# A change to a kernel

A Trainium2 kernel in raw Bass. Each change is traced through the code before it is run; then its result is given, and at the end why.

## The inputs

From the reference program:

~~~python
D_MODEL = 1024
BATCH = 1
SEQ = 512
DEPTH = 2
DEC_BATCH = 8
DEC_SEQ = 8
PAST_LEN = 512
PAGE_SIZE = 128
N_HEADS = 16
HEAD_DIM = D_MODEL // N_HEADS
N_A_LAYERS = DEPTH // 2
N_B_LAYERS = DEPTH - N_A_LAYERS
CONV_A_WIDTH = 31
FFN_CONV_WIDTH = 3
D_FF = ((8 * D_MODEL // 3 + 255) // 256) * 256
Q_BLOCK = 128
EPS = 1e-6
SB_BIAS_INIT = -7.0
kernel_name = 'yoco_conformer_stickbreak_decoder_step'
_drawn_inputs = setup_inputs
def setup_inputs(seed: int = 0) -> dict:
    key = jax.random.key(seed)
    ks = iter(jax.random.split(key, 40))
    def nrm(shape, scale):
        return jax.random.normal(next(ks), shape, jnp.float32) * scale
    def gain(shape):
        return 1.0 + nrm(shape, 0.05)
    n_pages = PAST_LEN // PAGE_SIZE
    n_used = DEC_BATCH * n_pages
    n_phys = n_used + n_used // 4
    page_table = jax.random.permutation(next(ks), n_phys)[:n_used].reshape(DEC_BATCH, n_pages).astype(jnp.int32)
    hd = N_HEADS * HEAD_DIM
    return {
        'x_prompt': nrm((BATCH, SEQ, D_MODEL), 1.0),
        'x_sample': nrm((DEC_BATCH, DEC_SEQ, D_MODEL), 1.0),
        'c_prompt': nrm((BATCH, D_MODEL), 1.0),
        'c_sample': nrm((DEC_BATCH, D_MODEL), 1.0),
        'state_conv_a': nrm((N_A_LAYERS, DEC_BATCH, CONV_A_WIDTH - 1, D_MODEL), 0.5),
        'state_ffn_conv': nrm((DEPTH, DEC_BATCH, FFN_CONV_WIDTH - 1, D_FF), 1.0),
        'cache_k': nrm((n_phys, PAGE_SIZE, N_HEADS, HEAD_DIM), 1.0),
        'cache_v': nrm((n_phys, PAGE_SIZE, N_HEADS, HEAD_DIM), 1.0),
        'page_table': page_table,
        'w_ada': nrm((DEPTH, D_MODEL, 6 * D_MODEL), D_MODEL ** -0.5),
        'b_ada': nrm((DEPTH, 6 * D_MODEL), 0.02),
        'g_pre_mix': gain((DEPTH, D_MODEL)),
        'g_post_mix': gain((DEPTH, D_MODEL)),
        'g_pre_ffn': gain((DEPTH, D_MODEL)),
        'g_post_ffn': gain((DEPTH, D_MODEL)),
        'w_a_in': nrm((N_A_LAYERS, D_MODEL, 2 * D_MODEL), D_MODEL ** -0.5),
        'w_a_dw': nrm((N_A_LAYERS, CONV_A_WIDTH, D_MODEL), CONV_A_WIDTH ** -0.5),
        'b_a_dw': nrm((N_A_LAYERS, D_MODEL), 0.02),
        'ln_a_g': gain((N_A_LAYERS, D_MODEL)),
        'ln_a_b': nrm((N_A_LAYERS, D_MODEL), 0.02),
        'w_a_out': nrm((N_A_LAYERS, D_MODEL, D_MODEL), D_MODEL ** -0.5),
        'g_kv': gain((D_MODEL,)),
        'w_kv': nrm((D_MODEL, 2 * hd), D_MODEL ** -0.5),
        'w_q': nrm((N_B_LAYERS, D_MODEL, hd), 0.5 * D_MODEL ** -0.5),
        'w_o': nrm((N_B_LAYERS, hd, D_MODEL), hd ** -0.5),
        'b_sb': SB_BIAS_INIT + nrm((N_B_LAYERS, N_HEADS), 0.1),
        'w_ffn_up': nrm((DEPTH, D_MODEL, 2 * D_FF), D_MODEL ** -0.5),
        'w_ffn_dw': nrm((DEPTH, FFN_CONV_WIDTH, D_FF), FFN_CONV_WIDTH ** -0.5),
        'b_ffn_dw': nrm((DEPTH, D_FF), 0.02),
        'w_ffn_down': nrm((DEPTH, D_FF, D_MODEL), D_FF ** -0.5),
    }
def setup_inputs(seed=0):
    import zlib
    import numpy as np
    out = dict(_drawn_inputs(seed))
    spreads = {}
    factors = {'ln_a_b': 3.499, 'b_ffn_dw': 5.696}
    for name, (base, spread) in spreads.items():
        noise = np.random.default_rng([zlib.crc32(name.encode()), seed]).standard_normal(out[name].shape)
        drawn = base * np.exp(spread * noise) if base else spread * noise
        out[name] = __import__('jax').numpy.asarray(drawn.astype(out[name].dtype))
    for name, factor in factors.items():
        out[name] = (out[name] * factor).astype(out[name].dtype)
    return out
~~~

## The kernel

This version passes the check below. Parts that the changes do not touch are left out, as marked.

~~~python
from collections import namedtuple
from contextlib import ExitStack
import numpy as np
import concourse.bass as bass
from concourse import mybir
F32 = mybir.dt.float32
F32R = mybir.dt.float32r
BF16 = mybir.dt.bfloat16
I32 = mybir.dt.int32
ALU = mybir.AluOpType
ACT = mybir.ActivationFunctionType
P = 128
D = 1024
C = D // P
TP = 512
NS, TS = 8, 8
TT = TP + NS * TS
HALF = TT // 2
# ... lines 19 to 21 left out
FF = 2816
FC = FF // P
FH = FC // 2
# ... lines 25 to 47 left out
PIECES = 2 * C
# ... lines 49 to 54 left out
X_LOADS = 4
RING = 3
# ... lines 57 to 79 left out
def _blocks_in_order():
# ... lines 81 to 93 left out
    up, down = list(range(C)), list(range(C))[::-1]
# ... lines 95 to 106 left out
FIRST, FINAL = {}, {}
for _b, _bl in enumerate(BLOCKS):
    FIRST.setdefault((_bl.phase, _bl.layer, _bl.half), _b)
    FINAL[_bl.phase, _bl.layer, _bl.half] = _b
V0, K1, Q0, Q1, O0 = (FIRST[k] for k in (("v", 0, None), ("k", 0, 1), ("q", 0, 0), ("q", 0, 1), ("o", 0, 0)))
UP0, UP1 = FIRST["up", 0, 0], FIRST["up", 1, 0]
V_EARLY = 4
# ... lines 114 to 116 left out
    at = {}
# ... lines 118 to 125 left out
        elif not kept and key not in held:
# ... lines 127 to 136 left out
LOAD, LOAD_FIRST, SLOT, PRIOR = _loads()
# ... lines 138 to 142 left out
SLOT[KEY_SLOT_LOAD] = C + 1
def _banks():
    bank, free, drained = [], [], []
# ... lines 146 to 175 left out
NORM_STEPS = [(0, n, None) for n in FIRST_CHUNKS]
# ... lines 177 to 181 left out
STEP = {key: o for o, key in enumerate(NORM_STEPS)}
# ... lines 183 to 196 left out
CHAINS = [_chain(0, 0, 2, "a_out", 0, True), _chain(0, 1, 2, "a_out", 0, False)._replace(y_stat=0),
          _chain(1, 0, 3, "down", 0, False), _chain(1, 1, 3, "down", 0, True),
          _chain(2, 0, 5, "o", 0, True), _chain(2, 1, 5, "o", 0, False)._replace(y_stat=0),
          _chain(3, 0, None, "down", 1, False), _chain(3, 1, None, "down", 1, False)]
# ... lines 201 to 203 left out
STATS = [(c, what) for c, ch in enumerate(CHAINS) for what in (("y", "x") if ch.norm is not None else ("y",))]
STAT_AT = {key: n for n, key in enumerate(STATS)}
SILU_AT = {2: (0,), 3: (1,), 4: (2, 3), 5: (4, 5), 6: (6, 7, 8)}
RS_OF = {(ch.norm, ch.half): STAT_AT[c, "x"] + 1 for c, ch in enumerate(CHAINS) if ch.norm is not None}
RS_OF.update({(4, h): RS_OF[3, h] for h in range(2)})
EDGES = [layer * (2 + 2 * FC) + 2 + (2 * i + 2 if h else 0) for layer in range(DEPTH) for h in range(2) for i in range(FC)]
LAST_DOWN = {(0, 1): FINAL["down", 0, 0], (1, 0): FINAL["down", 0, 1], (1, 1): FINAL["down", 1, 0]}
def spread_steps(b):
    made, rounded, low = [], [], []
    for ch in CHAINS:
        if ch.norm is None or ch.tight:
            continue
# ... lines 216 to 218 left out
        for out, at in ((made, k), (rounded, k - 1), (low, k - 2)):
# ... lines 220 to 222 left out
def query_steps(b):
    made, split = [], []
    for h, start in ((0, K1), (1, Q0)):
# ... lines 226 to 236 left out
def trunk_kernel(nc, x_in, c_in, par_in, b_sb_in, w_ada, w_k8, w_down, state_a, state_f,
                 cache_kt, cache_v, page_table, y_out, conv_a_p, conv_a_s, ffn_tails, k_out, v_out):
    with ExitStack() as ctx:
        cursor = [16512]
        def place(name, shape, dtype=F32, at=None):
            size = int(np.prod(shape[1:])) * (2 if dtype == BF16 else 4)
            size = (size + 31) // 32 * 32
            here = cursor[0] if at is None else at[0]
            if at is None:
                cursor[0] += size
            else:
                at[0] += size
                assert at[0] <= at[1], (name, at)
            return nc.alloc_sbuf_tensor_at(name, shape, dtype, offset=here)
        def region(size):
            start = cursor[0]
            cursor[0] += size
            return lambda skip=0: [start + skip, start + size]
        def sem(name):
            return ctx.enter_context(nc.semaphore(name))
        x = place("x", [P, C, TT])
        raw_off = cursor[0]
        raw = [place(f"raw{s}", [P, FH * P]) for s in range(RING)]
        w_off = cursor[0]
        w_hi = [place(f"w_hi{s}", [P, FH * P], F32R) for s in range(RING)]
        w_lo = [place(f"w_lo{s}", [P, FH * P], F32R) for s in range(RING)]
# ... lines 263 to 268 stand in the diff
        bsb_row = place("bsb_row", [P, 1])
        one_row = place("one_row", [1, 64])
        mod = place("mod", [P, DEPTH, MODS, NB])
        a_mod = [place(f"a_mod{j}", [P, C, NB]) for j in range(2)]
# ... lines 273 to 276 left out
        ident = place("ident", [P, P], BF16)
        mask = place("mask", [P, P], BF16)
        mask_new = place("mask_new", [P, NS * TS], BF16)
        eps_col = place("eps_col", [P, 1])
        rs = place("rs", [P, TT])
        pages = place("pages", [1, NS * PAGES], I32)
        four_diag = place("four_diag", [P, ADA_TILES, NB])
        y_off = cursor[0]
        y = place("y", [P, C, TT])
        tri_at = [y_off, y_off + C * TT * 4]
        tri_f = place("tri_f", [P, P], at=tri_at)
        neg_ones_f = place("neg_ones_f", [P, P], at=tri_at)
        q_t = place("q_t", [P, PAIRS, TT], at=[y_off, y_off + C * TT * 4])
        wide = region(2 * FC * HALF * 4)
        at = wide()
        for n in range(RING, C + 1):
            w_hi.append(place(f"w_hi{n}", [P, C * P], F32R, at=at))
            w_lo.append(place(f"w_lo{n}", [P, C * P], F32R, at=at))
        act_hi = place("act_hi", [P, FC, HALF], F32R, at := wide())
        act_lo = place("act_lo", [P, FC, HALF], F32R, at)
        u_p = place("u_p", [P, C, WA - 1 + TP], at=(at := wide()))
        diag = place("diag", [P, DIAG_TILE, P], at=at)
        tap_sum = place("tap_sum", [P, TP], at=at)
        first_at = wide()
        ada_u = [place(f"ada_u{j}", [P, C * P], at=first_at) for j in range(6)]
        assert at[0] <= first_at[0]
        at[0] = first_at[0]
        u_s = place("u_s", [P, C, NS, WA - 1 + TS], at=at)
        ada_w = [place(f"ada_w{s}", [P, C * P], at=at) for s in range(ADA_RING)]
        last_at = [y_off + 2 * P * 4 * 2, y_off + C * TT * 4]
        ada_first = ada_w + ada_u
        ada_first += [place(f"ada_y{j}", [P, C * P], at=last_at) for j in range(4)]
        ada_first += [place(f"ada_s{j}", [P, C * P], at=[o, o + C * P * 4])
                      for j, o in enumerate((w_off + 2 * FH * P * 4, w_off + 5 * FH * P * 4))]
        ada_own = [place(f"ada_h{j}", [P, C * P], at=[h_off + j * C * P * 4, h_off + (j + 1) * C * P * 4])
                   for j in range(len(OWN_TILE))]
        ident_sum = place("ident_sum", [P, P], at=[h_off, h_off + P * P * 4])
        ada_again = [place(f"ada_g{j}", [P, C * P], at=[h_off + o, h_off + o + C * P * 4])
                     for j, (o, _) in enumerate(AGAIN_AT)]
        diag_more = place("diag_more", [P, PE_TAPS[-1] - DIAG_TILE, P], at=[h_off + 7 * C * P * 4, h_off + 9 * C * P * 4])
        k_t = place("k_t", [P, PAIRS, TT], at=(at := wide()))
# ... lines 318 to 323 stand in the diff
        y_sum = [place(f"y_sum{h}", [P, HALF], at=at) for h in range(2)]
        x_sq = place("x_sq", [P, 2, HALF], at=at)
        x_sum = place("x_sum", [P, 2, HALF], at=at)
        hn = [place(f"hn{j}", [P, HALF], at=at) for j in range(HN)]
        hn_s = place("hn_s", [P, C, NS * TS], at=at)
        shared = at[0] - temp()[0]
        s_prod = place("s_prod", [P, NS, TS, WA], at=temp())
        h_first = place("h_first", [P, 2, TP], at=temp())
        tap_prod = [place(f"tap_prod{j}", [P, TP], at=temp(NS * TS * WA * 4 + j * TP * 4)) for j in range(PRODS - 1)]
        c_raw = place("c_raw", [P, C, NB], at=temp())
        sq = place("sq", [P, 2, TT], at=temp(4 * HALF * 4))
        sig = place("sig", [P, TT], at=(at := temp(shared)))
        odd_taps = place("odd_taps", [P, TP], at=at)
        mod_t = place("mod_t", [P, 4 * P], at=at)
        c_act = place("c_act", [P, C, 32], at=at)
        tap_prod.append(place(f"tap_prod{PRODS - 1}", [P, TP], at=list(at)))
        sq_ln = [place("sq_ln0", [P, TT], at=temp(shared)), place("sq_ln1", [P, TT], at=at)]
        x_first = place("x_first", [P, TT], at=temp(shared))
        g_pad = [place(f"g_pad{j}", [P, WF - 1 + HALF], at=(at if j else (at := temp(shared)))) for j in range(2)]
        g_seq = [place(f"g_seq{j}", [P, NS, WF - 1 + TS], at=at) for j in range(2)]
        x_sq_spare = place("x_sq_spare", [P, 2, HALF], at=list(at))
        cv = place("cv", [P, HALF], at=at)
        val = place("val", [P, HALF], at=at)
        ge = place("ge", [P, HALF], at=at)
        prod = place("prod", [P, HALF], at=at)
        tails = place("tails", [P, FC, (1 + NS) * 2], at=at)
        f_state = place("f_state", [P, FC, NS * 2], at=at)
        at = [att_from, temp()[1]]
# ... lines 352 to 359 left out
        sp_new = place("sp_new", [P, PAIRS, NS * TS], at=at)
        key_at = at[0]
        k_page = [place(f"k_page{t}", [P, PAIRS * PAGE], at=at) for t in range(2)]
        w_hi.append(place(f"w_hi{C + 1}", [P, C * P], F32R, at=[key_at, key_at + C * P * 4]))
        w_lo.append(place(f"w_lo{C + 1}", [P, C * P], F32R, at=[key_at + C * P * 4, key_at + 2 * C * P * 4]))
# ... lines 365 to 368 left out
        at = behind_raw(0)
        ident_f = place("ident_f", [P, P], at=at)
        att_st = place("att_st", [P, PAIRS, 2, TS], at=at)
        sp_st = place("sp_st", [P, PAIRS, 2, TS], at=at)
        o_seq = place("o_seq", [P, 2 * P], at=behind_raw(1))
        q_seq = place("q_seq", [P, PAIRS, 4 * TS], at=behind_raw(2))
        s_one, s_two = ((RING_SLOT[O_LOAD] + n) % RING for n in (1, 2))
        k_page += [place(f"k_page{2 + t}", [P, PAIRS * PAGE], at=ring_at(raw_off, (O_LOAD + 2 * t) % RING)) for t in range(2)]
        v_page = [place(f"v_page{t}", [P, D], at=ring_at(w_off, n))
                  for t, n in enumerate((s_one, s_two, RING + s_one, RING + s_two))]
        ps = ctx.enter_context(nc.psum_tensor("ps", [P, 8, 512], F32))
# ... lines 380 to 386 left out
        def seq(ap):
            return ap.rearrange("p (s t) -> p s t", s=NS)
        def seq_all(tile):
            return tile[:, :, TP:TT].rearrange("p c (s t) -> p c s t", s=NS)
        def by_seq(ap):
            return ap.unsqueeze(3).to_broadcast([P, C, NS, TS])
# ... lines 393 to 398 left out
        w_in = [sem(f"w_in{s}") for s in range(RING)]
        s_hi, s_lo, gemm_done = sem("w_hi_made"), sem("w_lo_made"), sem("block_multiplied")
# ... lines 401 to 420 left out
        hn_made, hn_seq, silu_made, h_hi_ready, h_ready = (
            sem(n) for n in ("hn_made", "hn_seq_step", "silu_made", "h_hi_ready", "h_ready"))
        taps, conv_seq, conv_centred, pads_ready = (
            sem(n) for n in ("taps_added", "seq_taps_added", "conv_centred", "pads_zeroed"))
        cv_tap, conv_done, gelu_done = sem("cv_tap"), sem("conv_done"), sem("gelu_done")
        edge_put, tail_saved = sem("gate_edge_put"), sem("tail_saved")
        prod_done, act_hi_done, act_ready = sem("prod_done"), sem("act_hi_done"), sem("act_ready")
# ... lines 428 to 434 stand in the diff
        z_done, exped, capped, lned, sp_done, suffixed, att_done, av_done = (
            sem(n) for n in ("z_done", "exp_done", "exp_capped", "ln_done", "softplus_done", "suffix_added",
                             "att_done", "av_done"))
        sp_hi_done, sp_lo_done = sem("softplus_hi"), sem("softplus_lo")
# ... lines 439 to 450 left out
        def v_bank(half, t):
            return ((6, 7, 0, 1, 2), (4, 5, 6, 7, 0))[half][t]
# ... lines 453 to 456 left out
        def gate_number(bl):
            return (2 * bl.layer + bl.half) * FC + bl.unit // 2
# ... lines 459 to 464 left out
        def _(sp):
            for j in range(X_LOADS):
                pair = slice(C // X_LOADS * j, C // X_LOADS * (j + 1))
                sp.dma_start(x[:, pair, :], x_in[:, pair, :]).then_inc(s_x[j], 16)
            def ada_piece(n):
# ... lines 470 to 472 left out
                if n in OWN_TILE or n in OWN_AGAIN:
# ... lines 474 to 477 left out
                    else:
                        sp.wait_ge(gemm_done, 2 * C)
# ... lines 480 to 484 left out
            def weights(n):
                bl = BLOCKS[LOAD_FIRST[n]]
                src = w_down if bl.phase == "down" else w_k8
                if n >= RING:
                    sp.wait_ge(s_lo, n - RING + 1)
                sp.dma_start(raw[n % RING][:, 0:bl.k * P], src[bl.row]).then_inc(w_in[n % RING], 16)
# ... lines 491 to 520 left out
            sp.wait_ge(k_used, NS)
# ... lines 522 to 535 left out
        def _(pe):
            flat = ps[:].rearrange("p b c -> p (b c)")
            def bank_wait(b):
                for kind, k, count in FREE[b]:
                    pe.wait_ge((pair_free if kind == "pair" else bank_free)[k], count)
            def norm_wait(norm, kb, h):
                pe.wait_ge(h_ready, STEP[norm, kb, h] + 1)
            def both_halves(b, kbs=range(C)):
                s = SLOT[LOAD[b]]
                if 0 in kbs:
                    pe.wait_ge(s_lo, LOAD[b] + 1)
# ... lines 547 to 553 left out
                if C - 1 in kbs:
                    mm.then_inc(gemm_done, 1)
            def one_half(b, ready=None, kbs=None):
                bl, s = BLOCKS[b], SLOT[LOAD[b]]
                lo, hi = half_cols(bl.half)
                down = bl.phase == "down"
                kbs = range(bl.k) if kbs is None else kbs
                if 0 in kbs:
                    pe.wait_ge(s_lo, LOAD[b] + 1)
# ... lines 563 to 574 left out
                if bl.k - 1 in kbs:
                    mm.then_inc(gemm_done, 1)
# ... lines 577 to 598 left out
            def ada_piece(n):
                kb, h = n % PIECES // 2, n % 2
# ... lines 601 to 665 left out
            for q in range(QUARTERS):
                pe.wait_ge(first_seq_low, q + 1)
                for kb in (q, q + C // 2):
                    norm_wait(0, kb, None)
# ... lines 670 to 701 left out
            def square_sum(h, p):
                pe.wait_ge(sq_ready, h * (C // 2) + p + 1)
                pair = two(sq_ln[p % 2][:])
                for j in range(2):
                    mm = pe.matmul(ps[:, 2 * STAT + h, 0:HALF], lhsT=mean_w[:], rhs=pair[:, j, :],
# ... lines 707 to 720 left out
            def next_block(b):
                bl = BLOCKS[b]
                ready = None
                if bl.phase in ("a_out", "k", "q") and bl.pos == 0:
                    ready = lambda kb: norm_wait(NORM_OF[bl.phase], kb, bl.half)
                elif bl.phase == "up" and bl.pos == 0:
                    ready = lambda kb: norm_wait(5 if bl.layer else 2, kb, bl.half)
                elif bl.phase == "down" and bl.pos == 0:
                    ready = lambda kb: pe.wait_ge(act_ready, (2 * bl.layer + bl.half) * FC + bl.part * FH + kb + 1)
                before = [c for c, ch in enumerate(CHAINS) if ch.norm in (2, 5) and not ch.half and b - ch.ended == ch.x_stat + 1]
# ... lines 731 to 737 left out
            for kb in range(C):
                norm_wait(1, kb, 0)
                for b in range(2 * C, 2 * C + RING):
                    one_half(b, kbs=(kb,))
                if kb % 2 == 0:
                    square_sum(1, kb // 2)
                else:
                    late_pieces(2)
            def up_pair(b):
                bl = BLOCKS[b]
                for kb in range(C):
                    norm_wait(5 if bl.layer else 2, kb, bl.half)
                    one_half(b, kbs=(kb,))
                    if kb == C - 1:
                        y_stat(4 * bl.layer + 1)
                    one_half(b + 1, kbs=(kb,))
                chain_stats(b)
                chain_stats(b + 1)
            for b in range(2 * C + RING, V0):
                if b in (UP0, UP0 + 1):
                    if b == UP0:
                        up_pair(b)
                    continue
                if b == 2 * C + 3:
                    turn_group(GROUPS - 2)
                elif b == 2 * C + 7:
# ... lines 764 to 767 left out
            def v_block(n, tiles):
                b = V0 + n
                pe.wait_ge(s_lo, LOAD[b] + 1)
                for j in range(2):
                    kb = 2 * (n % 4) + j
# ... lines 773 to 787 stand in the diff
                    x_stat(3)
            for b in range(V0 - 4, V0):
                pe.wait_ge(bank_free[BANK[b]], DRAINED[b])
            pe.wait_ge(rs_ready, STAT_AT[3, "x"] + 1)
            for n in range(V_EARLY):
# ... lines 793 to 804 stand in the diff
                if i > 0:
                    pe.wait_ge(att_done, 2 * i)
                for c in range(4):
                    at, n = chunk_cols(c)
                    for j in range(2):
                        r, b0 = slice(HD * j, HD * j + HD), 3 * j * 512
# ... lines 811 to 813 left out
                for j in range(2):
                    b0 = 3 * j * 512
                    for c in range(4):
                        at, n = chunk_cols(c)
                        mm = pe.matmul(flat[:, b0 + at:b0 + at + P], lhsT=ident[:], rhs=mask[:],
                                       start=False, stop=True, skip_group_check=True)
                    mm.then_inc(z_done, 1)
            def suffix_part(j, i, low):
                b0, part = 3 * j * 512, (sp_lo if low else sp_hi)[j]
                pe.wait_ge(sp_lo_done if low else sp_hi_done, 2 * i + (j + 1))
                for c in range(4):
                    at, n = chunk_cols(c)
                    pe.matmul(flat[:, b0 + at:b0 + at + n], lhsT=tri_r[:], rhs=part[:, at:at + n],
                              start=False, stop=True, skip_group_check=True)
                for c in range(3):
                    at = chunk_cols(c)[0]
                    for c2 in range(c + 1, 4):
                        at2, n2 = chunk_cols(c2)
                        mm = pe.matmul(flat[:, b0 + at + (c2 - c) * P:b0 + at + (c2 - c) * P + n2],
                                       lhsT=neg_ones_r[:], rhs=part[:, at2:at2 + n2],
# ... lines 834 to 836 left out
            def av_pair(i):
# ... lines 838 to 840 left out
                for c in range(4):
                    at, n = chunk_cols(c)
                    for j in range(2):
                        mm = pe.matmul(ps[HD * j:HD * j + HD, 6, c * P:TP],
                                       lhsT=v_n[:, c, i * P + HD * j:i * P + HD * j + HD],
# ... lines 846 to 869 left out
                pe.wait_ge(seq_later, PAGES * (i + 1))
                mm = pe.matmul(ps[:, 7, :], lhsT=neg_ones_r[:].bitcast(F32), rhs=z_seq[:], start=False, stop=True,
                               skip_group_check=True)
                mm.then_inc(seq_suffixed, 1)
# ... lines 874 to 880 stand in the diff
                        pe.wait_ge(v_in[c], 16 * i + 16)
                    for j in range(4):
                        w = (att_s[:, c * P:(c + 1) * P] if c < PAGES else staged)[:, 32 * j:32 * j + 32]
                        v = (v_page[c] if c < PAGES else v_n[:, 4])[:, 256 * j:256 * j + 256]
# ... lines 885 to 887 left out
            def turn_output(i):
                pe.wait_ge(seq_o_copied, i + 1)
                columns = ident_f[:].rearrange("p (j a b) -> p j a b", a=2, b=2 * TS)
# ... lines 891 to 894 left out
            def new_scores():
                for b in (Q1 + C - 2, Q1 + C - 1):
                    pe.wait_ge(bank_free[BANK[b]], DRAINED[b])
                for p in range(PAIRS):
                    for j in range(2):
                        r = slice(HD * j, HD * j + HD)
                        mm = pe.matmul(ps[r, 7, p * 64:(p + 1) * 64], lhsT=k_t[r, p, TP:TT], rhs=q_t[r, p, TP:TT],
# ... lines 902 to 904 left out
                for j in range(2):
                    r = slice(HD * j, HD * j + HD)
# ... lines 907 to 909 left out
                for j in range(2):
                    r = slice(HD * j, HD * j + HD)
                    mm = pe.matmul(ps[r, 7, :], lhsT=ident[0:64, 0:64],
# ... lines 913 to 915 left out
            def new_suffix():
                pe.wait_ge(new_step, 6)
                for j in range(2):
                    r = slice(HD * j, HD * j + HD)
# ... lines 920 to 923 left out
            for n in range(C):
                next_block(Q1 + n)
                if n == 1:
                    pe.wait_ge(buffers_free, 1)
                    pe.wait_ge(v_act, 6)
                    pe.wait_ge(v_dve, 4)
# ... lines 930 to 932 left out
                elif n in (4, 5):
# ... lines 934 to 976 left out
            for b in range(O0 + 1, len(BLOCKS)):
                if b == O0 + C:
                    pe.wait_ge(seq_bank_free, NS)
# ... lines 980 to 994 left out
        def _(act):
# ... lines 996 to 1000 left out
            def split(n):
                s, cols = n % RING, BLOCKS[LOAD_FIRST[n]].k * P
                act.wait_ge(w_in[s], 16 * (n // RING) + 16)
# ... lines 1004 to 1010 left out
                if PRIOR[n] >= 0:
                    act.wait_ge(gemm_done, PRIOR[n] + 1)
                act.activation(w_hi[SLOT[n]][:, 0:cols], raw[s][:, 0:cols], ACT.Copy).then_inc(s_hi, 1)
# ... lines 1014 to 1017 left out
            def h_step(norm, n, h):
# ... lines 1019 to 1024 left out
                if norm == 4:
                    act.wait_ge(gemm_done, Q0 if h else K1)
                if n is None:
                    act.activation(h_hi[:, :, TP:TT], hn_s[:], ACT.Copy).then_inc(h_hi_ready, 1)
                    return
                lo, hi = half_cols(h) if norm == 3 else prompt_cols(h)
                if norm == 3:
                    act.activation(h_hi[:, n, lo:hi], hn[o % HN][:, 0:hi - lo], ACT.Copy).then_inc(h_hi_ready, 1)
# ... lines 1033 to 1041 left out
            def silu_hi(n, h):
# ... lines 1043 to 1045 left out
                act.activation(h_hi[:, n, lo:hi], hn[o % HN][:], ACT.Copy).then_inc(h_hi_ready, 1)
            def first_seq_round(q):
                act.wait_ge(first_seq_made, q + 1)
                act.activation(pair_of(h_hi, q)[:, :, TP:TT], pair_of(hn_s, q), ACT.Copy).then_inc(first_seq_hi, 1)
# ... lines 1050 to 1055 left out
            def copy_group(g):
                act.wait_ge(ada_done, PIECES * (g + 1))
                act.wait_ge(mod_turned, g)
                act.activation(mod_t[:], ps[:, 7 if g == GROUPS - 1 else 6, :], ACT.Copy).then_inc(mod_copied, 1)
# ... lines 1060 to 1103 left out
            for i in range(C):
                act.wait_ge(gemm_done, 2 * i + 1)
# ... lines 1106 to 1120 left out
                if i == C - 1:
                    act.wait_ge(gemm_done, 2 * C)
# ... lines 1123 to 1200 left out
            def drain_y(b):
# ... lines 1202 to 1207 left out
                act.wait_ge(gemm_done, b + 1)
# ... lines 1209 to 1213 left out
                ins = act.activation(y[:, n, lo:hi], bank[:, 0:hi - lo], ACT.Copy, scale=g_mod[r % 2][:, n, 0:1])
                if bl.half:
                    ins = act.activation(y[:, n, TP:TT], bank[:, HP:HALF], ACT.Copy)
                ins.then_inc(bank_free[BANK[b]], 1)
            def drain_gate(b):
                bl, g = BLOCKS[b], gate_number(BLOCKS[b])
                f, bank = bl.layer * FC + bl.unit // 2, ps[:, BANK[b], 0:HALF]
                act.wait_ge(gemm_done, b + 1)
                if g >= 2:
                    act.wait_ge(conv_done, g - 1)
                    act.wait_ge(tail_saved, g - 1)
                if bl.half == 0:
                    act.activation(g_pad[g % 2][:, 2:2 + HALF], bank, ACT.Copy)
                else:
                    act.activation(g_pad[g % 2][:, 2:2 + HP], bank[:, 0:HP], ACT.Copy)
                    act.activation(g_seq[g % 2][:, :, 2:2 + TS], seq(bank[:, HP:HALF]), ACT.Copy)
# ... lines 1230 to 1233 left out
            def drain_value(b):
                g = gate_number(BLOCKS[b])
                act.wait_ge(gemm_done, b + 1)
                if g > 0:
                    act.wait_ge(prod_done, g)
                act.activation(val[:], ps[:, BANK[b], 0:HALF], ACT.Copy).then_inc(bank_free[BANK[b]], 1)
                act.wait_ge(conv_done, g + 1)
                act.activation(ge[:], cv[:], ACT.Gelu_apprx_tanh).then_inc(gelu_done, 1)
            def gated_hi(b):
                bl, g = BLOCKS[b], gate_number(BLOCKS[b])
                act.wait_ge(prod_done, g + 1)
                if bl.unit == 1 and bl.half + bl.layer:
                    act.wait_ge(gemm_done, LAST_DOWN[bl.layer, bl.half] + 1)
                if g == 0:
                    act.wait_ge(conv_stored, 32)
                if g == 2 * FC:
                    act.wait_ge(kv_stored, 48)
                act.activation(act_hi[:, bl.unit // 2, :], prod[:], ACT.Copy).then_inc(act_hi_done, 1)
            def after_block(b):
                bl = BLOCKS[b]
                if bl.phase in ("a_out", "o") or (bl.phase == "down" and bl.part == 1):
                    drain_y(b)
                elif bl.phase == "up" and bl.unit % 2 == 0:
                    drain_gate(b)
                elif bl.phase == "up":
                    drain_value(b)
                elif bl.phase == "k":
                    lo, hi = half_cols(bl.half)
                    act.wait_ge(gemm_done, b + 1)
                    act.activation(k_t[:, bl.unit, lo:hi], ps[:, BANK[b], 0:HALF], ACT.Copy).then_inc(bank_free[BANK[b]], 1)
                elif bl.phase == "v" and bl.unit % 4 == 3:
# ... lines 1265 to 1273 stand in the diff
                    act.activation(q_t[:, bl.unit, lo:hi], ps[:, BANK[b], 0:HALF], ACT.Copy, scale=HD ** -0.5)\
                        .then_inc(bank_free[BANK[b]], 1)
                for norm, n, h in query_steps(b)[1]:
                    h_step(norm, n, h)
# ... lines 1278 to 1293 left out
            def softplus_hi(j, i):
# ... lines 1295 to 1297 left out
                act.activation(sp_hi[j][:], att[j][:], ACT.Copy).then_inc(sp_hi_done, 1)
# ... lines 1299 to 1315 left out
            for n in range(C):
# ... lines 1317 to 1321 left out
                elif n == 2:
                    ln(0, 0)
                    ln(1, 0)
                elif n == 3:
                    softplus_hi(0, 0)
                    softplus_hi(1, 0)
                elif n > 4 and n < 7:
# ... lines 1329 to 1338 left out
            act.wait_ge(bias_row, 1)
# ... lines 1340 to 1365 left out
            act.wait_ge(k_used, NS)
            split(KEY_SLOT_LOAD)
            seq_weights(PAIRS - 1)
            act.wait_ge(seq_av, NS)
# ... lines 1370 to 1379 left out
        def _(dve):
# ... lines 1381 to 1406 left out
            def norm_make(norm, n, h):
# ... lines 1408 to 1424 left out
                if o >= HN:
                    dve.wait_ge(h_ready, o - HN + 1)
# ... lines 1427 to 1433 left out
            def norm_low(norm, n, h):
                o = STEP[norm, n, h]
                dve.wait_ge(h_hi_ready, o + 1)
                if n is None:
                    dve.tensor_tensor(h_lo[:, :, TP:TT], hn_s[:], h_hi[:, :, TP:TT].bitcast(F32), ALU.subtract)\
                        .then_inc(h_ready, 1)
# ... lines 1440 to 1442 left out
                if norm in (1, 3):
                    dve.tensor_tensor(out, src, high, ALU.subtract).then_inc(h_ready, 1)
                else:
                    layer, at = SHIFT[norm]
                    dve.scalar_tensor_tensor(out=out, in0=src, scalar=mod[:, layer, at + n, 0:1], in1=high,
                                             op0=ALU.add, op1=ALU.subtract).then_inc(h_ready, 1)
# ... lines 1449 to 1468 left out
            def first_make(n):
                q, o = n % (C // 2), STEP[0, n, None]
                if o >= 2:
                    dve.wait_ge(h_ready, o - 1)
# ... lines 1473 to 1475 left out
            def first_low(n):
                dve.wait_ge(h_hi_ready, STEP[0, n, None] + 1)
                dve.scalar_tensor_tensor(out=h_lo[:, n, 0:TP], in0=h_first[:, n // (C // 2), :], scalar=mod[:, 0, n, 0:1],
                                         in1=h_hi[:, n, 0:TP].bitcast(F32), op0=ALU.add, op1=ALU.subtract)\
                    .then_inc(h_ready, 1)
# ... lines 1481 to 1541 left out
            def glu(i):
                dve.wait_ge(pair_free[0], i + 1)
                dve.wait_ge(gemm_done, 2 * i + 2)
# ... lines 1545 to 1639 left out
            def chain_steps(b):
                for c, ch in enumerate(CHAINS):
# ... lines 1642 to 1647 left out
                    if ch.norm is None:
                        continue
# ... lines 1650 to 1665 left out
            def gate_conv(b):
                bl, g = BLOCKS[b], gate_number(BLOCKS[b])
                i = bl.unit // 2
                f = bl.layer * FC + i
# ... lines 1670 to 1672 left out
                for j in (1, 0):
                    w, signal = prm("w_ffn_dw", f * WF + j), cv_tap if j else conv_done
                    parts = [(cv[:, 0:np_], pad[:, j:j + np_])]
                    if bl.half:
                        parts.append((seq(cv[:, HP:HALF]), sq_pad[:, :, j:j + TS]))
# ... lines 1678 to 1690 left out
                dve.wait_ge(act_hi_done, g + 1)
                dve.tensor_tensor(act_lo[:, i, :], prod[:], act_hi[:, i, :].bitcast(F32), ALU.subtract)\
                    .then_inc(act_ready, 1)
            def v_half(hf):
# ... lines 1695 to 1702 stand in the diff
                    gate_conv(b)
                elif bl.phase == "up":
                    gated(b)
                elif bl.phase == "v" and bl.unit % 4 == 3:
# ... lines 1707 to 1718 left out
                elif b == 2 * C + 6:
                    bias_mod(GROUPS - 1)
                if b == V0:
# ... lines 1722 to 1748 left out
            def seq_o(i):
                dve.wait_ge(seq_o_turned, i + 1)
                for lo in range(2):
                    if lo:
                        dve.wait_ge(seq_hi_done, i + 1)
                    for j in range(2):
                        r = slice(HD * j, HD * j + HD)
                        src = ps[r, 7, 256:384].rearrange("p (a t h q) -> p t a h q", a=2, h=2, q=TS)[:, :, :, j]
                        hi, low = (h[r, :, TP + i * TS:TP + (i + 1) * TS].rearrange("p (t a) q -> p t a q", a=2)
                                   for h in (h_hi, h_lo))
# ... lines 1759 to 1763 left out
            def pair_o(i):
                dve.wait_ge(av_done, i + 1)
                dve.tensor_copy(h_hi[:, i, 0:TP], ps[:, 6, :]).then_inc(pair_hi_done, 1)
                dve.wait_ge(pair_hi_done, i + 1)
                dve.tensor_tensor(h_lo[:, i, 0:TP], ps[:, 6, :], h_hi[:, i, 0:TP].bitcast(F32), ALU.subtract)\
# ... lines 1769 to 1783 left out
            dve.tensor_reduce(out=bsb_row[:], in_=bsb_sel[:], axis=mybir.AxisListType.X, op=ALU.add).then_inc(bias_row, 1)
# ... lines 1785 to 1823 left out
            dve.wait_ge(k_used, NS)
# ... lines 1825 to 1832 left out
        def _(pool):
# ... lines 1834 to 1838 left out
            pool.memset(ident[:], 1.0).then_inc(s_const, 1)
# ... lines 1840 to 1882 left out
            def split_ahead(b):
                for n in NEXT_LOADS.get(b, ()):
# ... lines 1885 to 1887 left out
                    pool.tensor_tensor(w_lo[s][:, 0:C * P], raw[n % RING][:, 0:C * P], w_hi[s][:, 0:C * P].bitcast(F32),
# ... lines 1889 to 1912 left out
            pool.affine_select(out=bsb_sel[:], in_=bsb_sel[:], compare_op=ALU.is_ge, fill=0.0, base=0,
                               pattern=[[-TS, HEADS]], channel_multiplier=1).then_inc(s_const, 1)
            pool.wait_ge(s_const, 20)
            pool.affine_select(out=bsb_sel[:], in_=bsb_sel[:], compare_op=ALU.is_ge, fill=0.0, base=TS - 1,
                               pattern=[[TS, HEADS]], channel_multiplier=-1).then_inc(s_const, 1)
            def first_half(layer):
                g0 = 2 * layer * FC
# ... lines 1920 to 1923 left out
                for i in range(FC):
                    b = FIRST["up", layer, 0] + 2 * i
                    wait_drained(pool, b)
                    pool.tensor_copy(tails[:, i, 0:2], g_pad[(g0 + i) % 2][:, HALF:HALF + WF - 1]).then_inc(tail_saved, 1)
            def second_half(layer):
                g0 = (2 * layer + 1) * FC
# ... lines 1930 to 1935 left out
                def save_tail(i):
# ... lines 1937 to 1940 left out
                    pool.tensor_copy(tails[:, i, 2:].rearrange("p (s t) -> p s t", t=2), g_seq[j][:, :, TS:TS + 2])\
                        .then_inc(tail_saved, 1)
                pool.wait_ge(tail_saved, g0)
                pool.wait_ge(s_fstate, 16 * (layer + 1))
                put_edge(0)
                for i in range(FC):
                    if i + 1 < FC:
                        put_edge(i + 1)
                    save_tail(i)
                if layer == DEPTH - 1:
                    pool.wait_ge(gemm_done, FINAL["up", layer, 1] + 1)
                    pool.tensor_copy(ident_sum[:], ident[:]).then_inc(ident_ready, 1)
                pool.wait_ge(tail_saved, g0 + FC)
                pool.dma_start(ffn_tails[layer], tails[:]).then_inc(tails_stored, 16)
            pool.wait_ge(mod_ready, GROUPS)
# ... lines 1956 to 1964 stand in the diff
                wait_drained(pool, b)
            pool.dma_start(k_out, k_t[:]).then_inc(kv_stored, 16)
            pool.wait_ge(tails_stored, 16)
            pool.wait_ge(h_ready, STEP[4, C - 1, 1] + 1)
            pool.tensor_copy(ident_f[:], ident[:]).then_inc(buffers_free, 1)
# ... lines 1970 to 1975 left out
            def stage_q(i):
                for j in range(2):
                    r = slice(HD * j, HD * j + HD)
                    for a in range(2):
                        at = 2 * TS * a + TS * j
                        pool.tensor_copy(q_seq[r, a:PAIRS:2, at:at + TS], q_t[r, a:PAIRS:2, TP + i * TS:TP + (i + 1) * TS])\
                            .then_inc(q_staged, 1)
            def stage_new(dst, src, i):
                for j in range(2):
                    r = slice(HD * j, HD * j + HD)
                    pool.tensor_copy(dst[r, :, j, :], src[r, :, i * TS:(i + 1) * TS]).then_inc(new_staged, 1)
# ... lines 1987 to 1989 left out
            pool.wait_ge(gemm_done, O0)
# ... lines 1991 to 1996 left out
            for i in range(1, NS):
# ... lines 1998 to 2006 left out
            pool.wait_ge(seq_o_turned, NS)
            pool.wait_ge(gemm_done, O0 + C + 2)
# ... lines 2009 to 2014 left out
_OUTS = [("y_t", (P, C, TT)), ("conv_a_p", (P, C, WA - 1)), ("conv_a_s", (P, C, NS, WA - 1 + TS)),
         ("ffn_tails", (DEPTH, P, FC, 2 * NB)), ("k_t", (P, PAIRS, TT)), ("v", (TT, D))]
# ... lines 2017 to 2021 left out
def kernel(**inputs):
# ... lines 2023 to 2025 left out
    tokens = np.concatenate([v["x_prompt"].reshape(TP, D), v["x_sample"].reshape(NS * TS, D)])
# ... lines 2027 to 2083 left out
~~~

## The check

Each version is built for the chip and then run in the instruction-level simulator with its race detector on. The run must end, and the outputs must be finite and agree with the reference within bounds. A version can fail by a data race, a semaphore race, a deadlock, NaN or inf, wrong values, a read of memory that it has not written, or a refusal by the build. The simulator fills memory that was never written with NaN and refuses most reads of bytes that still belong to an earlier tile.

## Change 1, to the kernel above

~~~diff
--- before.py
+++ after.py
@@ -263,6 +263,7 @@
         h_off = cursor[0]
         h_hi = place("h_hi", [P, C, TT], F32R)
         h_lo = place("h_lo", [P, C, TT], F32R)
+        h_both = place("h_both", [P, 2, C, TT], F32R, at=[h_off, cursor[0]])
         par = place("par", [P, N_PAR])
         bsb = place("bsb", [P, HEADS])
         bsb_sel = place("bsb_sel", [P, HEADS])
@@ -318,6 +319,9 @@
         v_n = place("v_n", [P, 5, D], at=at)
         att_new = place("att_new", [P, PAIRS, NS * TS], at=at)
         att_from = at[0]
+        values_at = list(at)
+        v_part = place("v_part", [P, 512], at=values_at)
+        two_eyes = place("two_eyes", [P, P], at=values_at)
         temp = region(229368 // 32 * 32 - cursor[0])
         at = temp()
         y_sq = [place(f"y_sq{j}", [P, HALF], at=at) for j in range(2)]
@@ -428,7 +432,8 @@
         v_act, v_dve = sem("v_read_act"), sem("v_read_dve")
         conv_stored, tails_stored, kv_stored, x_stored = (
             sem(n) for n in ("conv_stored", "tails_stored", "kv_stored", "x_stored"))
-        bias_row, v_doubled = sem("bias_row_summed"), sem("v_new_doubled")
+        bias_row, eyes_made = sem("bias_row_summed"), sem("two_identities_made")
+        v_summed, v_new = sem("v_new_halves_summed"), sem("v_new_copied")
         buffers_free, new_step = sem("attention_buffers_free"), sem("new_step")
         k_in, v_in = ([sem(f"{n}_page_in{s}") for s in range(PAGES)] for n in "kv")
         k_used, q_staged, new_staged = (sem(n) for n in ("k_pages_used", "q_seq_staged", "att_new_staged"))
@@ -773,15 +778,28 @@
                     if n < 4 and 4 in tiles:
                         norm_wait(3, kb, 1)
                     for t in tiles:
-                        m = P if t < 4 else TT - 4 * P
-                        if n == 4 and j == 0 and t in (2, 3, 4):
-                            pe.wait_ge(v_dve if t == 3 else v_act, 2 if t == 4 else 1)
+                        if t == 4:
+                            continue
+                        if n == 4 and j == 0 and t in (2, 3):
+                            pe.wait_ge(v_dve if t == 3 else v_act, 1)
                         for q, (a, w) in enumerate(((h_hi, w_hi), (h_lo, w_hi), (h_hi, w_lo))):
-                            mm = pe.matmul(ps[0:m, v_bank(n // 4, t), :], lhsT=a[:, kb, t * P:t * P + m],
+                            mm = pe.matmul(ps[:, v_bank(n // 4, t), :], lhsT=a[:, kb, t * P:t * P + P],
                                            rhs=w[SLOT[LOAD[b]]][:, j * 512:(j + 1) * 512],
                                            start=(kb == 0 and q == 0), stop=(kb == C - 1 and q == 2))
                 if 4 in tiles:
+                    if n == 4:
+                        pe.wait_ge(v_act, 2)
+                    for j in range(2):
+                        for q, w in enumerate((w_hi, w_lo)):
+                            mm = pe.matmul(ps[:, v_bank(n // 4, 4), :], lhsT=h_both[:, :, 2 * (n % 4) + j, TP:TT],
+                                           rhs=w[SLOT[LOAD[b]]][:, j * 512:(j + 1) * 512],
+                                           start=(n % 4 + j + q == 0), stop=(n % 4 == 3 and j == 1 and q == 1))
                     mm.then_inc(gemm_done, 1)
+            def sum_new_values(hf):
+                pe.wait_ge(eyes_made, 4)
+                pe.wait_ge(v_act, 3 * hf + 3)
+                pe.matmul(ps[:, v_bank(hf, 4), :], lhsT=two_eyes[:], rhs=v_part[:], start=True, stop=True)\
+                    .then_inc(v_summed, 1)
             for n in range(V_EARLY):
                 v_block(n, (0, 1))
                 if n == 0:
@@ -793,12 +811,16 @@
                 v_block(n, (2, 3, 4))
             for n in range(V_EARLY, C):
                 v_block(n, range(5))
-            pe.wait_ge(v_act, 3)
+                if n == V_EARLY:
+                    sum_new_values(0)
+            pe.wait_ge(v_new, 1)
             pe.wait_ge(v_dve, 2)
             for b in range(K1, Q1):
                 if b == Q0:
-                    pe.wait_ge(v_act, 6)
+                    pe.wait_ge(v_new, 2)
                 next_block(b)
+                if b == K1 + 1:
+                    sum_new_values(1)
             def chunk_cols(c):
                 return ((0, 512), (512, 384), (1024, 256), (896, 128))[c]
             def z_pair(i):
@@ -874,7 +896,7 @@
             def seq_output(i):
                 pe.wait_ge(seq_att, i + 1)
                 pe.wait_ge(new_staged, 4 * i + 4)
-                pe.wait_ge(v_doubled, 16)
+                pe.wait_ge(v_new, 2)
                 staged = att_st[:].rearrange("p a j q -> p (a j q)")
                 for c in range(PAGES + 1):
                     if c < PAGES:
@@ -1265,9 +1287,10 @@
                     hf = bl.unit // 4
                     act.wait_ge(gemm_done, b + 1)
                     for t in (0, 2, 4):
-                        m = P if t < 4 else TT - 4 * P
-                        act.activation(v_n[0:m, t, hf * 512:(hf + 1) * 512], ps[0:m, v_bank(hf, t), :], ACT.Copy)\
-                            .then_inc(v_act, 1)
+                        if t == 4 and hf:
+                            act.wait_ge(v_summed, 1)
+                        act.activation(v_part[:] if t == 4 else v_n[:, t, hf * 512:(hf + 1) * 512],
+                                       ps[:, v_bank(hf, t), :], ACT.Copy).then_inc(v_act, 1)
                 elif bl.phase == "q":
                     lo, hi = half_cols(bl.half)
                     act.wait_ge(gemm_done, b + 1)
@@ -1695,8 +1718,13 @@
                 dve.wait_ge(gemm_done, V0 + 4 * hf + 4)
                 for t in (1, 3):
                     dve.tensor_copy(v_n[:, t, hf * 512:(hf + 1) * 512], ps[:, v_bank(hf, t), :]).then_inc(v_dve, 1)
+            def new_values(hf):
+                dve.wait_ge(v_summed, hf + 1)
+                dve.tensor_copy(v_n[:, 4, hf * 512:(hf + 1) * 512], ps[:, v_bank(hf, 4), :]).then_inc(v_new, 1)
             def after_block(b):
                 bl = BLOCKS[b]
+                if b in (V0 + V_EARLY + 1, K1 + 2):
+                    new_values(int(b > K1))
                 if bl.phase in ("a_out", "o") or (bl.phase == "down" and bl.part == 1):
                     drain_y(b)
                 elif bl.phase == "up" and bl.unit % 2 == 0:
@@ -1956,9 +1984,14 @@
             pool.dma_start(f_state[:], state_f[0]).then_inc(s_fstate, 16)
             first_half(0)
             second_half(0)
-            pool.wait_ge(v_act, 6)
+            pool.wait_ge(gemm_done, FINAL["down", 0, 1] + 1)
+            for j in range(2):
+                r = slice(64 * j, 64 * j + 64)
+                for a in range(2):
+                    pool.tensor_copy(two_eyes[r, 64 * a:64 * a + 64], ident[r, r]).then_inc(eyes_made, 1)
+            pool.wait_ge(v_act, 5)
             pool.wait_ge(v_dve, 4)
-            pool.dma_start(v_n[64:P, 4, :], v_n[0:64, 4, :]).then_inc(v_doubled, 16)
+            pool.wait_ge(v_new, 2)
             pool.dma_start(v_out[0:TP].rearrange("(t p) c -> p t c", p=P), v_n[:, 0:4, :]).then_inc(kv_stored, 16)
             pool.dma_start(v_out[TP:TT], v_n[0:TT - TP, 4, :]).then_inc(kv_stored, 16)
             for b in (Q0 - 2, Q0 - 1):
~~~

### Trace

1. Hunks in order.
- `h_both` [P, 2, C, TT] F32R laid over `h_hi` and `h_lo`.
- `v_part` [P, 512] and `two_eyes` [P, P] placed after `att_new` in the wide region.
- `v_doubled` goes; `eyes_made`, `v_summed`, `v_new` arrive.
- `v_block`: tile 4 leaves the tile loop and becomes M = 128 products of `h_both`. `sum_new_values` is added in PE.
- PE: `sum_new_values(0)` after n = 4 and `sum_new_values(1)` after K1 + 1; waits before K1 and Q0 become `v_new`.
- `seq_output` waits `v_new` 2.
- ACT drains tile 4 to `v_part`, second half behind `v_summed` 1.
- DVE `new_values` copies the sum into `v_n[:, 4]`.
- Pool builds `two_eyes`; the doubling DMA goes; the stores' waits change.

2. `h_both` geometry. One tensor is 8·576·4 = 18432 bytes, a multiple of 32, so `h_lo` starts exactly 18432 after `h_hi`. `h_both` needs 36864, and `at=[h_off, cursor[0]]` gives 36864, so the assert holds. Index 0 is `h_hi` and index 1 is `h_lo`, byte for byte. Nothing is written as `h_both`; ACT writes `h_hi` and DVE writes `h_lo`, both as F32R. Whether the builder traces the rounding of an F32R operand by tensor name is not visible, and the Trainium skill does not say.

3. Space. The wide region is 2·22·288·4 = 50688. `k_t` 18432 + `v_n` 20480 + `att_new` 2048 = 40960; `v_part` ends at 43008 and `two_eyes` at 43520. `values_at` is a copy, so `att_from` is unchanged. The total SBUF extent does not grow.

4. Who else holds bytes 40960 to 43520 of that region? `act_lo` spans 25344 to 50688. Its last layer-0 reads are by down(0, 1), and Pool waits `gemm_done, FINAL["down", 0, 1] + 1` before writing `two_eyes`. ACT's `v_part` write follows `gemm_done` V0 + 4, later still. Slot 8 (`w_hi` at 40960 to 45056) overlaps as well. Slots 3 to 7 coincide with `k_t`, `v_n` and `att_new`; the lines that assign slots in the k/v/q phases are left out, so use of slot 8 there cannot be read. No printed line shows it in use.

5. The attention tiles at `att_from` also overlap. Pool reaches `buffers_free` only after `pool.wait_ge(v_new, 2)`, which implies both sums have read `two_eyes` and `v_part`. PE waits `buffers_free` at n = 1 of Q1. The printed score work follows that.

6. Operands of tile 4. lhsT `h_both[:, :, 2*(n%4)+j, TP:TT]` has 2·64 = 128 columns, rhs 512, output one bank of 512 fp32. Rows 0 to 63 gather hi·w_hi + hi·w_lo; rows 64 to 127 gather lo·w_hi + lo·w_lo. The last term is new and only brings the sum nearer the full product. Two free dimensions on the stationary side fit the pattern form; the partition comes from dim 0.

7. Accumulation flags. Half 0: n = 0, j = 0, q = 0 gives start; n = 3, j = 1, q = 1 gives stop. Half 1: n = 4 gives n % 4 = 0, start again; n = 7 stops. Between them, n = 1 never starts. For n < 4 the second pass `(2, 3, 4)` executes the tile-4 block once, the first pass `(0, 1)` skips it. `mm` is its last product and increments `gemm_done` once per block, as before. MATMULs complete in program order, so that increment covers tiles 0 to 3.

8. Inputs ready? For n < 4 the j loop calls `norm_wait(3, kb, 1)` for both kb before the new products. `h_ready` is raised by the low write, which itself follows the high one. The overwrite by norm 4 waits `gemm_done` K1 or Q0, after all V blocks.

9. Banks in half 1. Tile 2 bank 6 waits `v_act` 1, tile 3 bank 7 waits `v_dve` 1, tile 4 bank 0 waits `v_act` 2, which is half 0's tile 2 drain. All come before the first start in each bank.

10. `sum_new_values(0)`: bank 2. `v_act` 3 is the third ACT drain (t = 0, 2, 4), which both fills `v_part` and empties bank 2. PE overwrites it, DVE reads on `v_summed` 1, and PE's K1 waits `v_new` 1. The old wait `v_act` 3 is implied. No bank 2 access is left unordered.

11. `sum_new_values(1)`: bank 0, `v_act` 6. ACT's sixth drain waited `v_summed` 1, so `v_part` is not overwritten under the first sum. Could K1 to Q0 - 1 use bank 0? The old code let them run on `v_act` 3 while bank 0 was guarded only by `v_act` 6 at Q0, so the printed waits imply they stay off it; bank assignment itself is left out. Q0 waits `v_new` 2, which implies `v_summed` 2 and `v_act` 6.

12. `two_eyes` values. For j, a in 0, 1 the block [64j, 64a] gets `ident[r, r]`, a 64 identity: four copies, four increments, full cover. The product gives row m = part[m % 64] + part[m % 64 + 64], in rows 0 to 63 and repeated in 64 to 127. That matches the repeat the DMA made. Both operands are F32, and the Pool copies are SBUF only.

13. Deadlock? PE after block V0 + 4 waits `eyes_made` 4: Pool needs the FFN of layer 0 and down(0, 1) only. It waits `v_act` 3: ACT at V0 + 3. ACT at V0 + 7 waits `v_summed` 1, already issued before V0 + 5. DVE at V0 + 5 waits `v_summed` 1, needing PE through V0 + 4 only. DVE at K1 + 2 waits `v_summed` 2, needing PE through K1 + 1 and ACT's `v_act` 6. PE at K1 needs `v_new` 1 from DVE at V0 + 5. Low weights for K1 and K1 + 1 would have to be produced by DVE no earlier than K1 + 2 to close a cycle, yet PE needs them before those blocks could finish in the old order as well.

14. Semaphores. Each new one is raised by one engine in order: Pool, PE, DVE. `v_act` 5 in Pool covers half 1 tiles 0 and 2; `v_dve` 4 covers tiles 1 and 3; `v_new` 2 covers tile 4. Both `v_out` stores are therefore behind their writers.

15. Remaining reader: `seq_output` reads `v_n[:, 4]` on 128 partitions behind `v_new` 2, each half having been written on all 128 rows by DVE. Nothing reads the removed `v_doubled` in printed lines.

16. Weighing: no printed line yields a fault. The riskiest new access is the reuse of `v_part` and bank 2 around the first sum, closed by `act.wait_ge(v_summed, 1)` and `pe.wait_ge(v_new, 1)`. The residual doubts are slot 8's unseen use and a builder check on `h_both`. The forecast is a pass.

Verdict before the run: it passes the check (chance of passing: 80 in 100).

### Result

The version was refused by the build.

~~~text
AssertionError: matmul: the stationary operand (lhsT) lowers to [[9216, 128], [4608, 2], [1, 64]], which must be a [K, M] pattern with exactly one free dimension (got 3 dims including the partition dim); slice or rearrange lhsT so its free dims merge (the compiler back end: "RHS AP can only have one free dimension")
  line 2105, in kernel: trunk_kernel(nc, *args.values(), *outs.values())
  line 540, in trunk_kernel: @block.tensor
  line 811, in _: v_block(n, (2, 3, 4))
  line 794, in v_block: mm = pe.matmul(ps[:, v_bank(n // 4, 4), :], lhsT=h_both[:, :, 2 * (n % 4) + j, TP:TT],
~~~

## Trying a fix

The message says the stationary operand lowers to `[[9216, 128], [4608, 2], [1, 64]]`, while a [K, M] pattern may hold one free dimension. `h_both[:, :, 2 * (n % 4) + j, TP:TT]` takes 64 adjacent columns from each of two tensors 8·576 = 4608 elements apart, so the dims cannot merge; the aliased `h_both` line set this off. A repair can store the high and low columns side by side, 128 per chunk, behind the norm's last write. Pool is free there and writes F32R already. The first V pass holds four weight loads with `RING = 3`, so slot 8, over `two_eyes` and `v_part`, is likely in use; all three tiles therefore go to `y`, idle between norm 3 of half 1 and `q_t`. No other printed stationary operand has this slip.

~~~diff
--- before.py
+++ after.py
@@ -264,5 +264,4 @@
         h_hi = place("h_hi", [P, C, TT], F32R)
         h_lo = place("h_lo", [P, C, TT], F32R)
-        h_both = place("h_both", [P, 2, C, TT], F32R, at=[h_off, cursor[0]])
         par = place("par", [P, N_PAR])
         bsb = place("bsb", [P, HEADS])
@@ -320,5 +319,6 @@
         att_new = place("att_new", [P, PAIRS, NS * TS], at=at)
         att_from = at[0]
-        values_at = list(at)
+        values_at = [y_off + 2048, y_off + C * TT * 4]
+        h_both = place("h_both", [P, C, 2 * NS * TS], F32R, at=values_at)
         v_part = place("v_part", [P, 512], at=values_at)
         two_eyes = place("two_eyes", [P, P], at=values_at)
@@ -435,4 +435,5 @@
         bias_row, eyes_made = sem("bias_row_summed"), sem("two_identities_made")
         v_summed, v_new = sem("v_new_halves_summed"), sem("v_new_copied")
+        both_made = sem("high_and_low_packed")
         buffers_free, new_step = sem("attention_buffers_free"), sem("new_step")
         k_in, v_in = ([sem(f"{n}_page_in{s}") for s in range(PAGES)] for n in "kv")
@@ -791,6 +792,8 @@
                         pe.wait_ge(v_act, 2)
                     for j in range(2):
+                        if n < 4:
+                            pe.wait_ge(both_made, 4 * n + 2 * j + 2)
                         for q, w in enumerate((w_hi, w_lo)):
-                            mm = pe.matmul(ps[:, v_bank(n // 4, 4), :], lhsT=h_both[:, :, 2 * (n % 4) + j, TP:TT],
+                            mm = pe.matmul(ps[:, v_bank(n // 4, 4), :], lhsT=h_both[:, 2 * (n % 4) + j, :],
                                            rhs=w[SLOT[LOAD[b]]][:, j * 512:(j + 1) * 512],
                                            start=(n % 4 + j + q == 0), stop=(n % 4 == 3 and j == 1 and q == 1))
@@ -1986,4 +1989,8 @@
             second_half(0)
             pool.wait_ge(gemm_done, FINAL["down", 0, 1] + 1)
+            for kb in range(C):
+                pool.wait_ge(h_ready, STEP[3, kb, 1] + 1)
+                for j, part in enumerate((h_hi, h_lo)):
+                    pool.tensor_copy(h_both[:, kb, 64 * j:64 * j + 64], part[:, kb, TP:TT].bitcast(F32)).then_inc(both_made, 1)
             for j in range(2):
                 r = slice(64 * j, 64 * j + 64)
~~~

Each stationary slice is now 128 adjacent elements, one free dimension. `both_made` reaches 16, two per chunk, and PE waits for each pair before its products. The three tiles take 4096 + 2048 + 512 bytes of `y`, past the first 2048. `h_ready` for half 1 should follow every read of `y`, and `q_t` is written only after both sums. The remaining risks are an unseen user of `y` in that window and a wait cycle around `new_values`; a pass is more likely than not. Chance of passing: 75 in 100.

The patched version failed with a data race.

~~~text
RaceCondition: Serialization hazard (Pool instruction with Q7 core 4 reading SBUF partitions 64-79 then Pool instruction with Q7 core 0 reading SBUF partitions 64-79): the earlier instruction is Pool instruction #256 and engine Pool is only synchronized with Pool instructions through #239 when the current instruction issues; two Q7 cores both reading, or both writing, the same 16 SBUF partitions at the same time can corrupt data and hang the Pool engine (seen on trn2 hardware). Make the Pool engine wait for the earlier instruction's completion before it issues the current one.
Earlier instruction:
I-20326 :  PL TensorCopy out=[dt.float32r@h_both_137_set+960:[[1024, 128], [1, 64]]] in=[dt.float32@h_lo_60_set+4544:[[4608, 128], [1, 64]]]  update:S[high_and_low_packed]++1
Current instruction:
[cut]
~~~

### A second try, on top of the first

The first fault is gone: the build took the packed stationary operand. The first patch fell short on Pool, and its own copies bring about the new message. Instruction #256 writes `h_both` from `h_lo` over 128 partitions, so core 4 holds partitions 64-79. The current instruction is cut; it is likely the `two_eyes` copy with `r = slice(64, 128)`, whose cores are counted from partition 64, which gives those partitions to core 0. Pool is synchronized with itself only through #239, so both cores may read the same partitions at once. A repair can wait for all sixteen pack copies before the first copy that starts at 64. `both_made` counts exactly those. Later full-width copies follow `v_new` 2, which already implies `eyes_made` 4.

~~~diff
--- before.py
+++ after.py
@@ -1993,4 +1993,5 @@
                 for j, part in enumerate((h_hi, h_lo)):
                     pool.tensor_copy(h_both[:, kb, 64 * j:64 * j + 64], part[:, kb, TP:TT].bitcast(F32)).then_inc(both_made, 1)
+            pool.wait_ge(both_made, 2 * C)
             for j in range(2):
                 r = slice(64 * j, 64 * j + 64)
~~~

The wait for `2 * C` = 16 lets every pack copy finish before any `two_eyes` copy issues, so cores 4 and 0 no longer meet on partitions 64-79. Only Pool's own earlier increments are awaited, so no cycle can arise. The four `two_eyes` copies give each partition the same core in both halves. The open risk is a later fault in the reused `y` bytes or in the bank order that the race hid; a pass is likelier. Chance of passing: 80 in 100.

The patched version passed the check.

The pass confirms a stationary operand the build accepts and Pool copies ordered by `both_made`; it was not run on a chip. The patch cures both faults and keeps the products at M = 128. It gives up reading `h_hi` and `h_lo` in place: 16 Pool copies precede `two_eyes`. The wait could stand just before the copies that start at partition 64. The move to `y` guessed at left-out lines; no run tested it alone. The race message's current instruction is cut, so that it was a `two_eyes` copy starting at partition 64 is inferred from the code.

## Why change 1 failed

The stationary operand of an ordinary matmul (no `perf_mode=DoubleRow`) must lower to [K, M] with exactly one free dimension; the rule comes from the build's message. Before the change each tile's `lhsT` was one run inside `h_hi` or `h_lo`. The second rule, that two Q7 cores may not both read, or both write, the same 16 partitions at once, comes from the race message. `pool.wait_ge(tail_saved, g0 + FC)` had kept it between the tail copies and `two_eyes`; the pack copies came after that wait.

On a chip. The build refuses this version, so no program exists and nothing reaches a chip.

The trace in hindsight. Step 6 went wrong. It reached the exact operand and counted 128 columns, then closed with "Two free dimensions on the stationary side fit the pattern form". That took the general multi-dimensional access pattern as enough for a stationary operand, with no line or page on that operand cited. The shape was computable from `place("h_both", [P, 2, C, TT], ...)`. The stationary operands in printed products such as `a[:, kb, t * P:t * P + P]`, `k_t[r, p, TP:TT]` and `tri_r[:]` have one free dimension, which called for an open doubt about the new one.

Step 2 looked for a builder objection to `h_both` in the F32R name rather than in the shape, and step 16 carried it only as "a builder check on `h_both`", beside a doubt about slot 8, without naming the operand's shape. Its "no printed line yields a fault" is false: the printed `lhsT=h_both[:, :, 2 * (n % 4) + j, TP:TT]` is the fault. The slot doubt was not settled by a run: the build refused the version first, and the patched version has its tiles in `y`.

Step 11 closed bank 0 by what the old waits imply, which is inference from the passing code. Step 13 ended its cycle check the same way. Neither bears on the refusal, and the patched version, which keeps those banks and waits, ran to the end with the race detector silent.

To carry over. When a change feeds an ordinary matmul a new slice as `lhsT`, write out its lowered [step, count] list and check that everything after the partition dimension merges into one free dimension. Two blocks of columns a tensor apart do not merge, even if their total is a legal 128. When a change adds Pool compute instructions, compare their start partitions with those of the other Pool instructions that no completion wait separates from them, and put such a wait wherever two Q7 cores could both read, or both write, the same 16 partitions.
